# A change to a kernel

A Trainium2 kernel in raw Bass. Each change is traced through the code before it is run; then its result is given, and at the end why.

## The inputs

From the reference program:

~~~python
D_MODEL = 1024
BATCH = 1
SEQ = 256
DEPTH = 2
N_MIXERS = 2
D_FF = 2816
HG_HEADS = 8
HG_KEY = D_MODEL // HG_HEADS
HG_VAL = D_MODEL // HG_HEADS
HG_CHUNK = 64
FOX_HEADS = 16
FOX_HEAD_DIM = D_MODEL // FOX_HEADS
Q_BLOCK = 128
N_HG_LAYERS = (DEPTH + 1) // 2
N_FOX_LAYERS = DEPTH // 2
EPS = 1e-6
MASK_VALUE = -1e30
MIN_GATE = 1e-30
N_MEM = 256
N_MIXERS_2 = 3
HEAD_DIM = 64
MIX_HEADS = 12
MIX_WIDTH = MIX_HEADS * HEAD_DIM
XA_HEADS = 4
XA_WIDTH = XA_HEADS * HEAD_DIM
OUT_IN = MIX_WIDTH + XA_WIDTH
ROPE_THETA = 500000.0
ROT_DIM = HEAD_DIM // 4
LN_EPS = 1e-5
RMS_EPS = 1e-6
DEEPNORM_ALPHA = (2.0 * DEPTH) ** 0.25
DEEPNORM_BETA = (8.0 * DEPTH) ** -0.25
NSA_KV_HEADS = 4
NSA_GROUP = MIX_HEADS // NSA_KV_HEADS
NSA_KV_WIDTH = NSA_KV_HEADS * HEAD_DIM
CMP_LEN = 32
CMP_STRIDE = 16
CMP_HIDDEN = 128
SEL_BLOCK = 64
SEL_TOPK = 16
WINDOW = 512
NSA_QBLOCK = 32
NSA_IN = MIX_WIDTH + 6 * NSA_KV_WIDTH + 3 * MIX_HEADS + XA_WIDTH
MLA_Q_RANK = 256
MLA_KV_RANK = 128
def setup_inputs(seed=0):
    out = dict(first_inputs(seed))
    for name, value in second_inputs(seed + 1).items():
        if name != "x":
            out[name + "_2"] = value
    return out
def setup_inputs(seed=0):
    import zlib
    import numpy as np
    out = dict(_drawn_inputs(seed))
    spreads = {}
    factors = {'fox_q_norm_g': 6.041,
     'fox_k_norm_g': 5.54,
     'nsa_cmp_pe_2': 7.529,
     'mla_q_norm_2': 8.0,
     'mla_kv_norm_2': 8.0,
     'moe_b_grp_2': 8.0,
     'moe_b_exp_2': 8.0}
    for name, (base, spread) in spreads.items():
        noise = np.random.default_rng([zlib.crc32(name.encode()), seed]).standard_normal(out[name].shape)
        drawn = base * np.exp(spread * noise) if base else spread * noise
        out[name] = __import__('jax').numpy.asarray(drawn.astype(out[name].dtype))
    for name, factor in factors.items():
        out[name] = (out[name] * factor).astype(out[name].dtype)
    return out
~~~

## The kernel

This version passes the check below. Parts that the changes do not touch are left out, as marked.

~~~python
from contextlib import ExitStack
import numpy as np
import concourse.bass as bass
from concourse import mybir
F32 = mybir.dt.float32
F32R = mybir.dt.float32r
BF16 = mybir.dt.bfloat16
I32 = mybir.dt.int32
U32 = mybir.dt.uint32
ALU = mybir.AluOpType
ACT = mybir.ActivationFunctionType
X_AXIS = mybir.AxisListType.X
ds = bass.ds
P = 128
D = 1024
KD = D // P
T = 256
TT = T // P
FF = 2816
HG_H, HG_CHUNK = 8, 64
FOX_H, HD = 16, 64
NSA_H, NSA_KV, GROUP = 12, 4, 3
N_CMP, CMP_STRIDE, CMP_LEN = 15, 16, 32
XA_H = 4
MLA_H, MLA_K, MLA_NOPE, MLA_ROPE = 12, 96, 64, 32
# ... lines 26 to 34 left out
ARENA = 17408
NSA_ROT, NSA_THETA = 16, 500000.0
MLA_THETA = 10000.0
C_IDENT, C_ONES, C_EPS, C_LNEPS = 0, 128, 256, 257
C_ROTN, C_ROTM = 258, 386
C_CAUSAL = 514
C_CMPADD, C_CMPMUL = 898, 928
C_LEVEL = 958
C_RESET = C_LEVEL + 1024
C_INVN, C_INVM = C_RESET + 256, C_RESET + 257
# ... lines 45 to 51 left out
def constants():
# ... lines 53 to 56 left out
    for first, half, at in [(0, 8, C_ROTN), (64, 8, C_ROTN), (64, 16, C_ROTM)]:
# ... lines 58 to 66 left out
    for n in range(7):
        L = 1 << n
# ... lines 69 to 74 left out
    for first in (0, 64):
# ... lines 76 to 89 left out
    def inc(self, ins):
        ins.then_inc(self.sem, 1)
        self.n += 1
        return self.n
    def wait(self, eng, n=None):
        eng.wait_ge(self.sem, self.n if n is None else n)
# ... lines 96 to 101 left out
    def plan(self, dmas):
        n = len(self.targets)
        self.landed[n % SLOTS] += 16 * dmas
        self.targets.append(self.landed[n % SLOTS])
        return n
# ... lines 107 to 114 left out
        self.psum = psum
# ... lines 116 to 118 left out
    def plan(self, *names):
        for name in names:
            b = len(self.number) % 4
            self.own[b] += 1
            self.plan_by(name, self.ready[b], self.own[b])
# ... lines 124 to 128 left out
    def claim(self, pe, name):
        n = self.number[name]
        if n >= 4:
            pe.wait_ge(self.free[n % 4], n // 4)
        return self.at(name)
    def filled(self, ins, name):
        ins.then_inc(self.ready[self.number[name] % 4], 1)
    def wait(self, eng, name):
        eng.wait_ge(*self.done_at[name])
        return self.at(name)
    def read(self, ins, name):
        ins.then_inc(self.free[self.number[name] % 4], 1)
    def release(self, eng, name):
        eng.sem_inc(self.free[self.number[name] % 4], 1)
    def wait_read(self, eng, name):
        n = self.number[name]
        eng.wait_ge(self.free[n % 4], n // 4 + 1)
R_NORM, R_LB, R_HGN, R_LNG, R_LNB, R_FQ, R_FK, R_MQ, R_MKV, N_ROWS = 0, 48, 56, 57, 89, 121, 122, 123, 125, 126
class Core:
    def __init__(self, ctx, nc, a):
# ... lines 149 to 171 left out
        with ExitStack() as split:
            split.enter_context(nc.sbuf_tensor("before_units", [P, ARENA + 4 * KD * T], F32))
            self.more_units = split.enter_context(nc.sbuf_tensor("more_units", [P, 2, 2, 2 * T], F32))
        self.arena = f32("arena", [P, ARENA])
        self.wide = f32("wide", [P, 2, KD, T])
# ... lines 177 to 184 left out
        self.plan = f32("moe_plan", [1, 2], I32)
# ... lines 186 to 192 left out
        self.psum = ctx.enter_context(nc.psum_tensor("banks", [P, 8, 512], F32))
        self.acc = self.psum[:, 0:4, :].rearrange("p b (h t) -> p (b h) t", h=2)
        self.banks = Banks(ctx, nc, self.psum)
# ... lines 196 to 235 left out
        self.act_seq, self.dve_seq, self.pool_seq = Counted(s("act_seq")), Counted(s("dve_seq")), Counted(s("pool_seq"))
# ... lines 237 to 255 left out
    def keep_busy(self, pe, out, n, cols=512):
        for _ in range(n):
            pe.matmul(out[:, 0:cols], self.zeros[:, 0:P], self.zeros[:, 0:cols], start=True, stop=True, skip_group_check=True)
    def const(self, at, n, p=P):
        return self.c[0:p, at:at + n]
    @property
    def ident(self):
# ... lines 263 to 266 left out
class Start:
    def __init__(self, k):
        self.k = k
        self.fill = k.ring.plan(1)
        self.rows = k.cat.rearrange("p k t -> p (k t)")[:, 0:P]
        self.pe_rows = k.cat.rearrange("p k t -> p (k t)")[0:32, P:2 * P]
# ... lines 273 to 284 left out
        for at, n, src in [
            (R_NORM, 48, a["norm_g"].rearrange("l n (k p) -> (l n k) p", p=P)),
            (R_LB, 8, a["hg_lb_logits"].rearrange("l (k p) -> (l k) p", p=P)),
            (R_HGN, 1, a["hg_out_norm_g"]),
            (R_LNG, 32, a["ln_g_2"].rearrange("l n (k p) -> (l n k) p", p=P)),
            (R_LNB, 32, a["ln_b_2"].rearrange("l n (k p) -> (l n k) p", p=P)),
# ... lines 291 to 294 left out
        for half in (0, HD):
# ... lines 296 to 303 left out
        for dst, src in k.small_loads():
# ... lines 305 to 321 left out
    def dve(self, dve):
        k, b = self.k, self.k.banks
        for q in range(4):
            src = b.wait(dve, f"x{q}")
            ins = dve.tensor_copy(k.x[:, 2 * q:2 * q + 2, :].rearrange("p k t -> p (k t)"), src)
# ... lines 327 to 339 left out
        self.k, self.row, self.i, self.turn, self.first = k, row, k.norms, k.x_turns, k.xn_tiles
# ... lines 341 to 359 left out
        src = k.banks.wait(act, f"norm{self.i}")[:, 0:T]
# ... lines 361 to 372 left out
class Ffn:
# ... lines 374 to 377 left out
        self.j0, self.split, self.norm, self.turn = k.steps, k.splits, k.norms, k.x_turns
# ... lines 379 to 392 left out
        k, r, half = self.k, self.k.ring, self.body // 2
# ... lines 394 to 422 left out
        half = slice(part * KD * P, (part + 1) * KD * P)
# ... lines 424 to 509 left out
        k, at = self.k, (part * KD + kk) * P
# ... lines 511 to 613 left out
    def dve_input(self, dve):
        k = self.k
        for c in range(4):
            if not self.j0 and c == 2:
                self.dve_first_gate(dve)
            for kk in (2 * c, 2 * c + 1):
                dve.wait_ge(k.xs_hi, self.hi0 + kk + 1)
                ins = dve.scalar_tensor_tensor(out=k.x_lo[:, kk], in0=k.x[:, kk], scalar=self.gain(kk),
# ... lines 622 to 727 left out
class Mixer:
    block_fill = None
    following = None
    def plan_blocks(self, blocks, per_fill=3):
        self.block_fill = self.block_fill or {}
        for at in range(0, len(blocks), per_fill):
            some = blocks[at:at + per_fill]
            n = self.k.ring.plan(len(some))
            for i, (name, src) in enumerate(some):
                self.block_fill[name] = (n, i, src)
    def sp_blocks(self, eng, names=None):
        k, last = self.k, None
        for n, i, src in [self.block_fill[name] for name in names or self.block_fill]:
# ... lines 741 to 746 left out
    def block(self, name):
        n, i, src = self.block_fill[name]
        width = src.shape[1]
        return n, self.k.ring.slot(n)[:, i * 2048:i * 2048 + KD * width].rearrange("p (k n) -> p k n", k=KD)
# ... lines 751 to 754 left out
    def plan_pieces(self, fill, w, cols, per):
        k, made = self.k, []
        for kk in range(0, KD, per):
            made.append(k.n_pieces)
            self.piece_list.append((k.n_pieces, fill, w[:, kk:kk + per, cols]))
            k.n_pieces += 1
        return made
    def plan_columns(self, name, source, parts):
        fill, w = source
        self.jobs[name] = [(self.plan_pieces(fill, w, slice(at, at + n), 4), n, to) for at, n, to in parts]
        self.plan_done([name], name)
    def plan_rows(self, names, fill, w, width):
        self.jobs[names[0]] = (self.plan_pieces(fill, w, slice(0, width), min(KD, PIECE // width)), width)
        self.plan_done(names, names[0])
    def plan_done(self, banks, job):
        k = self.k
        for name in banks:
            k.banks.plan_by(name, k.piece_used, PIECES + k.n_pieces)
        self.job_end[job] = len(self.piece_list)
    def plan_split(self):
        self.piece_list, self.jobs, self.job_end, self.act_at, self.dve_at = [], {}, {}, 0, 0
# ... lines 776 to 787 left out
    def pe_tile(self, pe, out, made, n, x, split=None):
        for i, m in enumerate(made):
            per = KD // len(made)
            hi, lo = self.piece_parts(m, per, n)
            pe.wait_ge(self.k.piece_lo, m + 1)
            for j in range(per):
                kk = i * per + j
                if split is not None and kk % 2 == 0:
                    pe.wait_ge(self.k.xs_lo, 4 * split + kk // 2 + 1)
                last = self.pe_three(pe, out, (hi[:, j], lo[:, j]), (x[0][:, kk], x[1][:, kk]), kk == 0, kk == KD - 1)
            last.then_inc(self.k.piece_used, 1)
    def pe_columns(self, pe, name, split=None):
        k = self.k
        out = k.banks.claim(pe, name)
        for made, n, to in self.jobs[name]:
            self.pe_tile(pe, out[0:n, to:to + T], made, n, (k.half[1], k.half[0]), split)
    def pe_rows(self, pe, names):
        k = self.k
        made, width = self.jobs[names[0]]
        per = KD // len(made)
        banks = [k.banks.claim(pe, name) for name in names]
        outs = [banks[0][:, 0:width], banks[1][:, 0:width] if len(names) == 2 else banks[0][:, width:2 * width]]
        assert len(names) == 2 or len(made) == 1
        for i, m in enumerate(made):
            hi, lo = self.piece_parts(m, per, width)
            pe.wait_ge(k.piece_lo, m + 1)
            for t in range(TT):
                tok = slice(t * P, (t + 1) * P)
                for j in range(per):
                    kk = i * per + j
                    last = self.pe_three(pe, outs[t], (k.half[1][:, kk, tok], k.half[0][:, kk, tok]), (hi[:, j], lo[:, j]),
                                         kk == 0, kk == KD - 1)
            last.then_inc(k.piece_used, 1)
    def ahead(self, job):
        return min(self.job_end[job] + PIECES, self.in_pieces)
    def act_pieces(self, act, upto):
        k = self.k
        end = self.job_end[upto] if isinstance(upto, str) else upto
        while self.act_at < end:
            m, fill, raw = self.piece_list[self.act_at]
            if self.act_at == 0 or self.piece_list[self.act_at - 1][1] != fill:
                k.ring.wait_full(act, fill)
            act.wait_ge(k.piece_used, m + 1)
            act.activation(self.piece_parts(m, raw.shape[1], raw.shape[2])[0], raw, ACT.Copy).then_inc(k.piece_hi, 1)
            self.act_at += 1
    def dve_pieces(self, dve, upto):
        k = self.k
        end = self.job_end[upto] if isinstance(upto, str) else upto
        while self.dve_at < end:
            m, fill, raw = self.piece_list[self.dve_at]
# ... lines 838 to 879 left out
    def plan_out_pieces(self):
# ... lines 881 to 884 left out
        for n, half in self.out_order:
            fill = self.out_fills[n // 4]
# ... lines 887 to 896 left out
        for half, n in enumerate(self.out_fills):
# ... lines 898 to 903 left out
        for n, half in self.out_order:
# ... lines 905 to 916 left out
    def dve_out(self, dve, scale=1.0):
# ... lines 918 to 932 left out
class Hgrn2(Mixer):
    STEPS, PER_STEP = 16, 2
    def __init__(self, k, norm):
# ... lines 936 to 953 left out
        ar = k.arena
# ... lines 955 to 959 left out
        self.decay, at = [self.f], 5 * 2048
# ... lines 961 to 971 left out
        for half, n in enumerate(self.v_fills):
# ... lines 973 to 979 left out
    def step_banks(self, level, group):
        psum = self.k.psum
# ... lines 982 to 1024 left out
        for half in range(2):
# ... lines 1026 to 1090 left out
        src = b.wait(act, "hg_n")[0:HG_H, 0:T]
        b.read(act.activation(self.root, src, ACT.Sqrt, bias=k.const(C_EPS, 1, HG_H), scale=1.0 / P), "hg_n")
# ... lines 1093 to 1095 left out
    def dve_step(self, dve, i):
        k, seq = self.k, self.k.dve_seq
        level, group = i // 2 - 1, i % 2
        hs, ms = slice(4 * group, 4 * group + 4), slice(8 * group, 8 * group + 8)
        src = self.step_banks(level, group)
# ... lines 1101 to 1108 left out
        if level < 6:
# ... lines 1110 to 1112 left out
            keys, queries, ahead, behind = flat(self.kk, 0), flat(self.q, 1), decay(1), decay(0)
        else:
            keys, queries = self.kk[:, hs, 0:L], self.q[:, hs, T - L:T]
            ahead, behind = by[:, :, 0, 1:2].to_broadcast([P, 4, L]), by[:, :, 1, 0:1].to_broadcast([P, 4, L])
# ... lines 1117 to 1124 left out
        to = self.score[:, ms].rearrange("p m (b a l) -> p m b a l", a=2, l=L)[:, :, :, 1, :]
# ... lines 1126 to 1129 left out
        k, b, seq = self.k, self.k.banks, self.k.dve_seq
        dve.wait_ge(k.const_ready, 16)
        l, w, r = k.param[:, R_LB:R_LB + 8], k.lb_e[:], k.lb_r[:]
        for ins in (lambda: dve.tensor_tensor(w, l, l, ALU.subtract),
                    lambda: dve.tensor_scalar(w, w, 1.0, None, ALU.add),
                    lambda: dve.reciprocal(r, w),
                    lambda: dve.tensor_tensor(r, w, r, ALU.mult),
                    lambda: dve.tensor_tensor(k.lb[:], r, r, ALU.subtract),
                    lambda: dve.tensor_scalar(k.omlb[:], k.lb[:], -1.0, 1.0, ALU.mult, ALU.add)):
# ... lines 1139 to 1178 left out
class Attention(Mixer):
    TURN_LAG, COPY_LAG, VALUE_LAG, DEEP = 2, 3, 3, 4
# ... lines 1181 to 1195 left out
    def causal_unit(self, head, queries, keys, values, scale, gate=None, first=True, bias=None):
# ... lines 1197 to 1200 left out
        return dict(head=head, scores=scores, n=(P, T), masks=[k.const(C_CAUSAL + 256, P), k.const(C_CAUSAL + 128, T)], scale=scale,
                    gate=gate, values=values, spans=(T, P), blocks=((0, T), (1, 0), (1, P)), first=first)
    def full_unit(self, head, queries, keys, values, scale):
        k = self.k
        return dict(head=head, scores=[[(queries[:, t * P:(t + 1) * P], keys)] for t in range(TT)], n=(T, T),
                    masks=[k.const(C_CAUSAL, T)] * TT, scale=scale, gate=None, values=values, spans=(T, T),
                    blocks=((0, T), (1, 0), (0, T + P), (1, P)), first=True)
# ... lines 1208 to 1219 left out
    def pe_score(self, pe, i):
        k, pair = self.k, self.pairs[i]
        outs = [k.banks.claim(pe, f"{self.name}_s{i}_{half}") for half in range(2)]
        last = [None, None]
        for t, at, n in self.tiles(pair[0]):
# ... lines 1225 to 1229 left out
        for half in range(2):
# ... lines 1231 to 1236 left out
        for half in range(2):
# ... lines 1238 to 1244 left out
    def pe_value(self, pe, j):
        k, pair, g = self.k, self.pairs[j], self.u0 + j
# ... lines 1247 to 1253 left out
        at = 0
# ... lines 1255 to 1315 left out
    def dve_score(self, dve, i):
# ... lines 1317 to 1320 left out
        for half, u in enumerate(self.pairs[i]):
            name = f"{self.name}_s{i}_{half}"
            src = k.banks.wait(dve, name)
            for t, at, w in self.tiles(u):
                ins = dve.tensor_tensor_reduce(self.pr[i % self.DEEP][:, half, at:at + w], src[:, at:at + w], u["masks"][t], -u["scale"],
                                               -NEG_BIG, ALU.add, ALU.min, k.att_cols[:, 0, c, t, half:half + 1])
            k.banks.read(ins, name)
    def dve_weight(self, dve, j):
        k, seq, pair, g = self.k, self.k.dve_seq, self.pairs[j], self.u0 + j
# ... lines 1330 to 1339 left out
        for t, at, w in self.tiles(pair[0]):
            e = self.pr[j % self.DEEP][:, :, at:at + w]
            ins = dve.tensor_tensor(e, e, weight[:, t].unsqueeze(2).to_broadcast([P, 2, w]), ALU.mult)
# ... lines 1343 to 1347 left out
        src = k.psum[:, 2 + q % 2, :].rearrange("p (m t) -> p m t", m=2)
# ... lines 1349 to 1351 left out
class Fox(Attention):
    def __init__(self, k, norm):
        self.k, self.norm = k, norm
        a, ar, b = k.a, k.arena, k.banks
# ... lines 1356 to 1386 left out
        for h in range(FOX_H):
            pair, half = divmod(h, 2)
# ... lines 1389 to 1392 left out
    def sp(self, eng):
        k = self.k
        self.sp_blocks(eng)
        for half, n in enumerate(self.v_fills):
# ... lines 1397 to 1402 left out
        for half in range(2):
            for row, to, src in ((0, self.bq, self.c_hi), (1, self.bq, self.c_lo), (32, self.bk, self.n_hi), (33, self.bk, self.n_lo)):
                row += half * HD
                eng.dma_start(to[row:row + 1].bitcast(F32), src[half:FOX_H:2, :].bitcast(F32)).then_inc(self.bias_rows, 16)
# ... lines 1407 to 1436 left out
        for half in range(2):
# ... lines 1438 to 1444 left out
    def act(self, act):
        k, b = self.k, self.k.banks
        act.wait_ge(k.small_ready, k.small_all)
        act.activation(k.wz_split[:, 0], k.wz[:], ACT.Copy).then_inc(self.wz_ready, 1)
# ... lines 1449 to 1451 left out
        def root(kind):
            act.wait_ge(self.sq_used, 4 if kind == "k" else 8)
            act.activation(self.roots[kind], self.sums[kind], ACT.Sqrt, bias=k.const(C_EPS, 1, FOX_H), scale=1.0 / HD).then_inc(self.root_ready, 1)
        self.act_pieces(act, "fox_k0")
        for name in self.names:
# ... lines 1457 to 1476 left out
            if name == "fox_q1":
# ... lines 1478 to 1480 left out
                act.activation(self.ez, self.ez, ACT.Exp, scale=-1.0).then_inc(self.z_step, 1)
            if name == "fox_q2":
                act.wait_ge(self.z_step, 3)
                act.activation(self.ez, self.ez, ACT.Ln, bias=k.const(C_ONES, 1, FOX_H)).then_inc(self.z_step, 1)
        self.act_units(act)
        self.act_out(act)
    def dve(self, dve):
        k, b, seq = self.k, self.k.banks, self.k.dve_seq
# ... lines 1489 to 1492 left out
        def norm(kind):
            to, row = (self.kk, R_FK) if kind == "k" else (self.q, R_FQ)
# ... lines 1495 to 1501 left out
        def rroot(kind):
            dve.wait_ge(self.root_ready, 1 if kind == "k" else 2)
            dve.reciprocal(self.roots[kind], self.roots[kind]).then_inc(self.rroot_ready, 1)
        self.dve_pieces(dve, "fox_k0")
        src = b.wait(dve, "fox_z")[0:FOX_H, 0:T]
        dve.tensor_scalar(self.zb, src, k.bf[0:FOX_H, 0:1], None, ALU.add).then_inc(self.z_step, 1)
        dve.wait_ge(self.z_step, 1)
        b.release(dve, "fox_z")
        for name in self.names:
# ... lines 1511 to 1515 left out
            if name == "fox_q3":
# ... lines 1517 to 1521 left out
                dve.tensor_tensor_scan(self.cc, k.const(C_CAUSAL, T, FOX_H), self.ez, 0.0, ALU.add, ALU.add).then_inc(self.c_ready, 1)
# ... lines 1523 to 1534 left out
        k, seq = self.k, self.k.pool_seq
# ... lines 1536 to 1539 left out
        for half in range(2):
# ... lines 1541 to 1544 left out
class Rope:
# ... lines 1546 to 1550 left out
        self.angle, self.turns, self.half = (k.arena[:, n * 512:(n + 1) * 512].rearrange("p (r t) -> p r t", r=2) for n in range(3))
        self.reduced = k.s("rope_reduced")
    def act(self, act):
# ... lines 1554 to 1556 left out
        act.activation(self.half, self.angle, ACT.Sin, scale=0.5).then_inc(self.sined, 1)
    def dve(self, dve):
        k, seq = self.k, self.k.dve_seq
# ... lines 1560 to 1563 left out
        for r, col in ((0, C_INVN), (1, C_INVM)):
# ... lines 1565 to 1579 left out
        dve.tensor_scalar(k.rope[:, 0], self.half, -2.0, 1.0, ALU.mult, ALU.add).then_inc(k.rope_ready, 1)
class LayerNorm:
    def __init__(self, k, row, memory=None):
        self.k, self.row, self.i, self.memory = k, row, k.layer_norms, memory
        k.layer_norms += 1
        self.before = k.x_turns
# ... lines 1586 to 1615 left out
    def act(self, act):
# ... lines 1617 to 1623 left out
        src = b.wait(act, f"ln_v{i}")[:, 0:T]
# ... lines 1625 to 1628 left out
        for c in range(3):
            act.wait_ge(k.ln_scaled, 4 * i + c + 1)
            for kk in (2 * c, 2 * c + 1):
                g, bb = self.affine(kk)
                ins = act.activation(k.x[:, kk], k.xn[:, kk], ACT.Identity, scale=g, bias=bb)
            ins.then_inc(k.x_ready, 1)
    def affine(self, kk):
        return (self.k.param[:, at + self.row * KD + kk:at + self.row * KD + kk + 1] for at in (R_LNG, R_LNB))
    def dve(self, dve):
# ... lines 1638 to 1640 left out
        total = b.wait(dve, f"ln_m{i}")[:, 0:T].unsqueeze(1).to_broadcast([P, 2, T])
        for c in range(4):
            cs = slice(2 * c, 2 * c + 2)
            dve.scalar_tensor_tensor(out=k.xn[:, cs], in0=total, scalar=-1.0 / D, in1=k.x[:, cs],
                                     op0=ALU.mult, op1=ALU.add).then_inc(k.ln_centred, 1)
# ... lines 1646 to 1650 left out
        dve.reciprocal(k.rstd[:], k.std[:]).then_inc(k.ln_rstd, 1)
        dve.wait_ge(k.ln_rstd, i + 1)
        for c in range(4):
            cs = slice(2 * c, 2 * c + 2)
            dve.tensor_tensor(k.xn[:, cs], k.xn[:, cs], k.rstd[:].unsqueeze(1).to_broadcast([P, 2, T]), ALU.mult).then_inc(k.ln_scaled, 1)
        dve.wait_ge(k.ln_scaled, 4 * i + 4)
        for kk in (KD - 2, KD - 1):
            g, bb = self.affine(kk)
            dve.tensor_scalar(k.x[:, kk], k.xn[:, kk], g, bb, ALU.mult, ALU.add).then_inc(k.ln_last, 1)
# ... lines 1660 to 1663 left out
class MemoryRows:
# ... lines 1665 to 1667 left out
        self.xq, self.mk, self.mv, self.mem_t = (cut(a, n) for a, n in zip(at, (2, 2, 2, 8)))
        self.fill = k.ring.plan(2)
# ... lines 1670 to 1680 left out
    def pe_turned(self, pe):
        k, b, name = self.k, self.k.banks, self.name
        k.ring.wait_full(pe, self.fill)
# ... lines 1684 to 1710 left out
    def act_products(self, act):
        k, b, name = self.k, self.k.banks, self.name
        for part, to in (("mk", self.mk), ("mv", self.mv)):
            src = b.wait(act, f"{name}_{part}").rearrange("p (k t) -> p k t", k=2)
            b.read(act.activation(to, src, ACT.Copy), f"{name}_{part}")
        act.sem_inc(k.ring.free[self.fill % SLOTS], 1)
class Memory(Attention):
    def memory_units(self):
        m, units = self.memory, []
        for h in range(XA_H):
            pair, half = divmod(h, 2)
# ... lines 1722 to 1730 left out
    def dve_rotate(self, dve, name, raw, out, cos, sin, shape):
        k, b, seq = self.k, self.k.banks, self.k.dve_seq
        wide = lambda t: t.unsqueeze(1).to_broadcast(list(shape))
        rot = b.wait(dve, name + "_r")[raw.start_partition():raw.start_partition() + shape[0], 0:shape[1] * shape[2]]
        rot = rot.rearrange("p (m n) -> p m n", m=shape[1])
        seq.inc(dve.tensor_tensor(out, rot, wide(sin), ALU.mult))
        first = seq.n
        seq.inc(dve.tensor_tensor(raw, raw, wide(cos), ALU.mult))
        seq.wait(dve)
        b.read(dve.tensor_tensor(out, out, raw, ALU.add), name + "_r")
class Nsa(Memory):
    def __init__(self, k):
        self.k, self.rope = k, Rope(k)
        a, ar, b = k.a, k.arena, k.banks
        w = a["nsa_w_in_2"][0]
        offs = dict(q0=0, q1=256, q2=512, kc=768, vc=1024, ks=1280, vs=1536, kw=1792, vw=2048)
        col = lambda at, n=256: w[:, at:at + n]
        cut = lambda at, p, *s: ar[:p, at:at + int(np.prod(s))].rearrange(
            "p (a b) -> p a b", a=s[0])
        self.q, self.ks, self.kw = cut(0, P, 6, T), cut(1536, P, 4, T), cut(2560, P, 4, T)
        self.kc2, self.vc2 = cut(3584, P, NSA_KV + 1, T), cut(4864, P, NSA_KV + 1, T)
        self.vs, self.vw = cut(6144, P, 2, T), cut(8704, P, 2, T)
        self.kc, self.vc, self.ks_once, self.kw_once = (cut(10240 + n * 512, P, 2, T) for n in range(4))
# ... lines 1754 to 1759 stand in the diff
        self.gates, self.pe_bias = cut(8448, P, 2, 36), ar[:, 8520:8522]
        self.cmax, self.csum = cut(8528, P, TT, NSA_H), cut(8552, P, TT, NSA_H)
        heads = lambda at, p, n, m: ar[:p, at:at + n * m].rearrange("p (h n) -> p h n", h=n)
# ... lines 1763 to 1772 stand in the diff
        columns("kc")
        columns("vc")
        self.rotated = ["ks", "kw", "q0", "q1", "q2"]
        for i, n in enumerate(self.rotated):
            columns(n)
            if i:
                b.plan("nsa_" + self.rotated[i - 1] + "_r")
            if n == "kw":
                self.plan_rows(["nsa_vs0", "nsa_vs1"], *self.block("vs"), 256)
                self.plan_rows(["nsa_vw0", "nsa_vw1"], *self.block("vw"), 256)
# ... lines 1783 to 1798 stand in the diff
            for j, keys, v in ((1, self.ks, self.vs), (2, self.kw, self.vw)):
                for half in range(2):
                    h = 2 * pair + half
                    at, vcol = slice(half * HD, (half + 1) * HD), slice(h // GROUP * HD, (h // GROUP + 1) * HD)
                    units.append(self.causal_unit(h, self.q[at, pair], keys[at, h // GROUP], [v[:, m, vcol] for m in range(TT)], HD ** -0.5,
                                                  gate=self.gates[:, :, 6 * pair + j:6 * pair + j + 4:3], first=False))
        self.plan_units("nsa", units + self.memory_units(), ar[:, 10240:12288])
    def sp(self, eng):
        k = self.k
        self.memory.sp(eng)
# ... lines 1809 to 1820 left out
        for n, once, keys in (("ks", self.ks_once, self.ks), ("kw", self.kw_once, self.kw)):
            k.banks.wait_read(eng, f"nsa_{n}_r")
            for j in range(2):
                for half in range(2):
                    eng.dma_start(keys[half * HD:(half + 1) * HD, j:NSA_KV:2], once[j * HD:(j + 1) * HD]).then_inc(self.keys_placed, 16)
        self.sp_out(eng)
    def pe(self, pe):
# ... lines 1828 to 1844 left out
        def compressed():
# ... lines 1846 to 1853 left out
            pe.wait_ge(self.vc_spread, GROUP + 1)
            spread = self.hid_v.rearrange("p h n -> p (h n)")
            pe.matmul(out[:, 0:HD], spread[:, 0:P], k.cmp_w2[:, 1], start=True, stop=True)
            last = pe.matmul(out[0:HD, HD:2 * HD], spread[:, P:P + HD], k.cmp_w2[:, 1], start=True, stop=True)
            b.filled(last, "nsa_vcmp")
        for i, name in enumerate(self.rotated):
            self.pe_columns(pe, "nsa_" + name)
            if i:
                self.rotate(pe, i - 1)
            if name == "kw":
                self.pe_rows(pe, ["nsa_vs0", "nsa_vs1"])
                self.pe_rows(pe, ["nsa_vw0", "nsa_vw1"])
# ... lines 1866 to 1887 stand in the diff
        self.pe_out(pe)
    def pe_after_score(self, pe, step):
        k = self.k
        if step != 1:
            return
        pe.wait_ge(self.cmp_ready, 1)
        for t in range(TT):
            rows = self.pc[:, t].rearrange("p h n -> p (h n)")
            pe.transpose(k.psum[:, 2, t * P:(t + 1) * P], rows[:, 0:P], k.ident)
            last = pe.transpose(k.psum[0:HD, 2, T + t * P:T + (t + 1) * P], rows[:, P:P + HD], k.ident)
# ... lines 1898 to 1914 left out
    def act(self, act):
# ... lines 1916 to 1922 left out
        two = lambda t: t.rearrange("p (m t) -> p m t", m=2)
        for name, once in (("nsa_kc", self.kc), ("nsa_vc", self.vc)):
            self.act_pieces(act, self.ahead(name))
            b.read(act.activation(once, two(b.wait(act, name)), ACT.Copy), name)
        for i, name in enumerate(self.rotated):
            self.act_pieces(act, self.ahead("nsa_" + name))
            if i >= 3:
                b.wait_read(act, "nsa_" + self.rotated[i - 3] + "_r")
            b.read(act.activation(self.raw[i % 3], two(b.wait(act, "nsa_" + name)), ACT.Copy), "nsa_" + name)
            if name == "kw":
                for n, to in (("vs", self.vs), ("vw", self.vw)):
                    self.act_pieces(act, self.ahead(f"nsa_{n}0"))
                    for t in range(TT):
                        src = b.wait(act, f"nsa_{n}{t}")[:, 0:T]
                        b.read(act.activation(to[:, t], src, ACT.Copy), f"nsa_{n}{t}")
                for v, n in enumerate(("nsa_hk", "nsa_hv")):
                    act.wait_ge(self.pe_ready, v + 1)
                    src = b.at(n)[:, 0:4 * N_CMP].rearrange("p (h n) -> p h n", h=4)
                    act.activation(self.hid[v], src, ACT.Silu, bias=self.pe_bias[:, v:v + 1]).then_inc(self.hid_ready, 1)
                    act.wait_ge(self.hid_ready, v + 1)
                    b.release(act, n)
                self.release(act, self.w1_fill)
# ... lines 1945 to 1958 stand in the diff
        if step != 2:
            return
        k = self.k
        act.wait_ge(self.cmp_turned, 1)
        act.activation(self.pc_t[:, 0:T], k.psum[:, 2, 0:T], ACT.Copy).then_inc(self.cmp_turned, 1)
        act.activation(self.pc_t[0:HD, T:2 * T], k.psum[0:HD, 2, T:2 * T], ACT.Copy).then_inc(self.cmp_turned, 1)
    def dve(self, dve):
        k, b = self.k, self.k.banks
        self.rope.dve(dve)
# ... lines 1968 to 1975 stand in the diff
                self.dve_rotate(dve, "nsa_" + name, self.raw[i % 3], outs[i], cos, sin, (P, 2, T))
            if job == "vw0":
                for v, name in enumerate(("nsa_hk", "nsa_hv")):
# ... lines 1979 to 1986 stand in the diff
                    dve.tensor_tensor(to, src[0:p, at:at + HD].unsqueeze(1).to_broadcast([p, n, HD]),
# ... lines 1988 to 2014 stand in the diff
        dve.wait_ge(self.cmp_exped, 1)
        seq.inc(dve.tensor_tensor(pc, pc, mask(C_CMPMUL), ALU.mult))
        seq.wait(dve)
        seq.inc(dve.tensor_reduce(self.csum, pc, X_AXIS, ALU.add))
        seq.wait(dve)
# ... lines 2020 to 2026 stand in the diff
        dve.tensor_tensor(pc, pc, col(self.csum), ALU.mult).then_inc(self.cmp_ready, 1)
    def pool(self, pool):
        k = self.k
        pool.wait_ge(k.x_ready, 4 * self.turn)
        for v, to in enumerate((self.kc2, self.vc2)):
# ... lines 2032 to 2037 stand in the diff
        for g in range(GROUP):
            pool.tensor_copy(self.hid_v.rearrange("p (h g) n -> p h g n", g=GROUP)[:, :, g, 0:N_CMP], self.hid[1]).then_inc(self.vc_spread, 1)
class Mla(Memory):
    def __init__(self, k, memory):
        self.k = k
        a, ar, b = k.a, k.arena, k.banks
        cut = lambda at, p, *s: ar[:p, at:at + int(np.prod(s))].rearrange("p (a b) -> p a b", a=s[0])
        self.q, self.kk, self.v = cut(0, P, MLA_H, T), cut(3072, P, MLA_H, T), cut(6144, P, TT, MLA_H * HD)
        self.cq, self.ckv = cut(7680, P, 2, T), ar[:, 8192:8192 + T]
        self.kr_raw, self.kr = cut(8448, MLA_K, 1, T), cut(8704, MLA_K, 1, T)
        self.raw = [cut(8960 + n * 512, MLA_K, 2, T) for n in range(3)]
        self.std = cut(10496, P, 2, T)
        self.memory = memory
# ... lines 2051 to 2084 left out
    def pe(self, pe):
# ... lines 2086 to 2094 left out
        rot = k.c[0:MLA_K, C_ROTM:C_ROTM + MLA_K]
# ... lines 2096 to 2128 left out
    def act(self, act):
# ... lines 2130 to 2133 left out
        src = b.wait(act, "mla_cq").rearrange("p (m t) -> p m t", m=2)
# ... lines 2135 to 2138 left out
        act.activation(self.kr_raw[:, 0], src[0:MLA_K, T:2 * T], ACT.Copy).then_inc(self.kr_copied, 1)
# ... lines 2140 to 2143 left out
        act.activation(self.std[:, 0], src[:, 0:T], ACT.Sqrt, bias=k.const(C_EPS, 1), scale=1.0 / 256).then_inc(self.std_ready, 1)
        act.activation(self.std[:, 1], src[:, T:2 * T], ACT.Sqrt, bias=k.const(C_EPS, 1), scale=1.0 / P).then_inc(self.std_ready, 1)
# ... lines 2146 to 2161 left out
    def dve(self, dve):
        k, b = self.k, self.k.banks
        cos, sin = k.rope[0:MLA_K, 0, 1, :], k.rope[0:MLA_K, 1, 1, :]
# ... lines 2165 to 2168 left out
        for out, src, row, std in ((self.cq[:, 0], cq[:, 0:T], R_MQ, 0), (self.cq[:, 1], cq[:, T:2 * T], R_MQ + 1, 0),
                                   (self.ckv, ckv[:, 0:T], R_MKV, 1)):
            if row != R_MQ + 1:
                dve.reciprocal(self.std[:, std], self.std[:, std]).then_inc(self.rstd_ready, 1)
# ... lines 2173 to 2185 left out
    def pool(self, pool):
        pool.wait_ge(self.kr_ready, 1)
        pool.tensor_copy(self.kk[HD:MLA_K], self.kr[HD:MLA_K].to_broadcast([MLA_ROPE, MLA_H, T])).then_inc(self.kr_placed, 1)
class Moe:
    GROUPS, SLOTS_N, STEPS, TURN = G_N, G_N + 1, 2 * E_G, 2 * E_G + 1
    def __init__(self, k, layer, norm):
# ... lines 2192 to 2206 left out
        sq, wide = flat(k.sq[:]), flat(k.wide[:, 1])
# ... lines 2208 to 2278 left out
    def pe(self, pe):
# ... lines 2280 to 2311 left out
        pe.wait_ge(sem["gates"], self.layer + 1)
# ... lines 2313 to 2329 left out
    def pe_gather(self, pe, slot, c):
        k, b = self.k, self.k.banks
        first = isinstance(slot, int)
# ... lines 2333 to 2533 left out
    def dve_route(self, dve):
# ... lines 2535 to 2543 left out
        top, total, top_e, two, both = self.cols[0:5]
        wide = lambda t: t.to_broadcast([P, TT, 4])
# ... lines 2546 to 2688 left out
def make_stages(k, stages):
    a = k.a
    made = []
# ... lines 2692 to 2718 left out
def build(nc, a, stages=99):
    with ExitStack() as ctx:
        k = Core(ctx, nc, a)
        start = Start(k)
        made = make_stages(k, stages)
        finish = Finish(k)
        block = ctx.enter_context(nc.Block())
# ... lines 2726 to 2774 left out
~~~

## The check

Each version is built for the chip and then run in the instruction-level simulator with its race detector on. The run must end, and the outputs must be finite and agree with the reference within bounds. A version can fail by a data race, a semaphore race, a deadlock, NaN or inf, wrong values, a read of memory that it has not written, or a refusal by the build. The simulator fills memory that was never written with NaN and refuses most reads of bytes that still belong to an earlier tile. The race detector takes semaphore waits and drains, with what follows from them, as order. Queue order serves between TensorE's matmuls and transposes, except in the row-tile case below; on another engine it does not order a compute instruction's write after an earlier compute instruction's read, whatever the distance. It also counts as data races, when nothing orders them, two engines on one PSUM bank and 32-partition quadrant, reads included; two matmuls from different row tiles of one tiling mode into one bank and quadrant; and two Pool instructions in which different Q7 cores both read or both write the same 16 partitions, the cores being counted from each operand's start partition. A wait on an engine's compute instruction covers its earlier compute instructions. Most reads of SBUF or PSUM bytes last written under another tensor's name are refused, padding included.

## Change 1, to the kernel above

~~~diff
--- before.py
+++ after.py
@@ -1754,6 +1754,8 @@
         self.raw = [cut(12544 + n * 512, P, 2, T) for n in range(3)]
         self.hid = [cut(14080 + n * 64, P, 4, N_CMP) for n in range(2)]
         self.kcmp, self.kcmp_raw = cut(14208, P, 4, N_CMP), cut(14272, P, 4, N_CMP)
+        self.kcmp_pairs = ar[:, 8576:8704].rearrange("p (h e n) -> p h e n", h=4, e=2)
+        self.gate_t = ar[0:36, 5568:5824]
         self.memory = MemoryRows(k, 0, "nsa", (6656, 7168, 7680, 8192))
         self.memory.plan_turned()
         self.memory.plan_products()
@@ -1763,10 +1765,10 @@
         self.vc_low, self.vc_high = heads(3584, P, 8, HD), heads(4096, HD, 4, HD)
         self.pc = ar[:, 4352:4864].rearrange("p (t h n) -> p t h n", t=TT, n=16)
         self.pc_t, self.hid_v = ar[:, 4864:5376], heads(5376, P, NSA_H, 16)
-        self.first, self.then = ("kc", "vc", "ks", "kw", "vs", "vw"), ("q0", "q1", "q2", "xq", "gt")
+        self.first, self.then = ("kc", "vc", "ks", "kw", "vs", "vw"), ("q0", "q1", "q2", "gt", "xq")
         self.plan_blocks([(n, col(offs[n])) for n in self.first])
         self.w1_fill = k.ring.plan(1)
-        self.plan_blocks([(n, col(offs[n])) for n in self.then[:3]] + [("xq", col(2340)), ("gt", col(2304, 36))])
+        self.plan_blocks([(n, col(offs[n])) for n in self.then[:3]] + [("gt", col(2304, 36)), ("xq", col(2340))])
         self.plan_out("nsa", a["w_out_2"][0])
         self.plan_split()
         columns = lambda n: self.plan_columns("nsa_" + n, self.block(n), [(0, P, 0), (P, P, T)])
@@ -1783,16 +1785,19 @@
                 b.plan("nsa_hk", "nsa_hv")
             if n == "q1":
                 b.plan("nsa_kcmp", "nsa_vcmp")
+        fill, w = self.block("gt")
+        self.jobs["nsa_gt"] = [(self.plan_pieces(fill, w, slice(0, 36), KD), 36, 0)]
+        self.plan_done(["nsa_gt"], "nsa_gt")
         b.plan("nsa_kcmp_r", "nsa_q2_r")
         columns("xq")
-        b.plan("nsa_cs0", "nsa_cs1")
-        self.plan_rows(["nsa_gt"], *self.block("gt"), 36)
+        b.plan("nsa_gt_r", "nsa_cs")
         self.plan_out_pieces()
         s = lambda n: k.s("nsa_" + n)
         self.cat_ready, self.pe_ready, self.hid_ready = s("cat"), s("pe"), s("hid")
         self.pe_placed, self.pe_cleared = s("pe_placed"), s("pe_cleared")
         self.pairs_placed, self.keys_placed = s("pairs_placed"), s("keys_placed")
         self.vc_spread, self.vc_ready = s("vc_spread"), s("vc_ready")
+        self.kcmp_low = s("kcmp_low")
         self.cmp_shifted, self.cmp_exped, self.cmp_ready, self.cmp_turned = s("cmp_shifted"), s("cmp_exped"), s("cmp_ready"), s("cmp_turned")
         units = []
         for pair in range(NSA_H // 2):
@@ -1866,22 +1871,32 @@
                 hidden()
             if name == "q1":
                 compressed()
-        k.keep_busy(pe, k.psum[:, 0, :], 16)
+        self.pe_columns(pe, "nsa_gt")
         self.pe_rotate(pe, "nsa_kcmp", flat(self.kcmp_raw), k.const(C_ROTN, P), (P, 4 * N_CMP))
         self.rotate(pe, len(self.rotated) - 1)
-        self.pe_columns(pe, "nsa_xq")
+        xq, split = b.claim(pe, "nsa_xq"), (k.half[1], k.half[0])
+        made, n, to = self.jobs["nsa_xq"][0]
+        self.pe_tile(pe, xq[0:n, to:to + T], made, n, split)
+        b.wait_read(pe, "nsa_gt")
+        out = b.claim(pe, "nsa_gt_r")
+        for t in range(TT):
+            last = pe.transpose(out[:, t * 36:(t + 1) * 36], self.gate_t[:, t * P:(t + 1) * P], k.ident[0:36, 0:36])
+        b.filled(last, "nsa_gt_r")
+        pe.wait_ge(self.kcmp_low, 1)
         b.wait_read(pe, "nsa_kcmp_r")
         b.wait_read(pe, "nsa_q2_r")
-        for half in range(2):
-            out, at = b.claim(pe, f"nsa_cs{half}"), slice(half * HD, (half + 1) * HD)
-            for t in range(TT):
-                for pair in range(NSA_H // 2):
-                    col = (t * NSA_H // 2 + pair) * 16
-                    last = pe.matmul(out[:, col:col + N_CMP], self.q[at, pair, t * P:(t + 1) * P], self.kcmp[at, (2 * pair + half) // GROUP],
-                                     start=True, stop=True)
-            b.filled(last, f"nsa_cs{half}")
-        self.pe_rows(pe, ["nsa_gt"])
-        b.wait_read(pe, "nsa_gt")
+        out = b.claim(pe, "nsa_cs")
+        for t in range(TT):
+            for pair in range(NSA_H // 2):
+                col = (t * NSA_H // 2 + pair) * 32
+                low, high = (2 * ((2 * pair + half) // GROUP) + half for half in range(2))
+                keys = self.kcmp_pairs.rearrange("p h e n -> p (h e) n")[:, low:high + 1:high - low]
+                last = pe.matmul(out[:, col:col + 32].rearrange("p (e n) -> p e n", e=2), self.q[:, pair, t * P:(t + 1) * P], keys,
+                                 start=True, stop=True)
+        b.filled(last, "nsa_cs")
+        made, n, to = self.jobs["nsa_xq"][1]
+        self.pe_tile(pe, xq[0:n, to:to + T], made, n, split)
+        b.wait_read(pe, "nsa_xq")
         pe.wait_ge(self.vc_ready, 2)
         pe.wait_ge(self.keys_placed, 128)
         self.pe_units(pe)
@@ -1945,14 +1960,15 @@
             if name == "q1":
                 src = b.wait(act, "nsa_kcmp")[:, 0:4 * N_CMP].rearrange("p (h n) -> p h n", h=4)
                 b.read(act.activation(self.kcmp_raw, src, ACT.Copy), "nsa_kcmp")
-        self.act_pieces(act, self.ahead("nsa_xq"))
-        b.read(act.activation(self.memory.xq, two(b.wait(act, "nsa_xq")), ACT.Copy), "nsa_xq")
-        self.act_pieces(act, "nsa_gt")
-        src = two(b.wait(act, "nsa_gt")[:, 0:72])
-        b.read(act.activation(self.gates, src, ACT.Sigmoid), "nsa_gt")
+        self.act_pieces(act, self.ahead("nsa_gt"))
+        b.read(act.activation(self.gate_t, b.wait(act, "nsa_gt")[0:36, 0:T], ACT.Copy), "nsa_gt")
+        self.act_pieces(act, "nsa_xq")
+        src = two(b.wait(act, "nsa_gt_r")[:, 0:72])
+        b.read(act.activation(self.gates, src, ACT.Exp, scale=-1.0), "nsa_gt_r")
         act.wait_ge(self.cmp_shifted, 1)
         pc = self.pc[:, :, 0:NSA_H, 0:N_CMP]
         act.activation(pc, pc, ACT.Exp).then_inc(self.cmp_exped, 1)
+        b.read(act.activation(self.memory.xq, two(b.wait(act, "nsa_xq")), ACT.Copy), "nsa_xq")
         self.act_units(act)
         self.act_out(act)
     def act_before(self, act, step):
@@ -1968,8 +1984,8 @@
         self.dve_input(dve, k.x)
         cos, sin = k.rope[:, 0, 0, :], k.rope[:, 1, 0, :]
         outs = [self.ks_once, self.kw_once] + [self.q[:, 2 * n:2 * n + 2] for n in range(3)]
-        after = dict(zip(("kw", "q0", "q1", "q2", "xq"), enumerate(self.rotated)))
-        for job in ("kc", "vc", "ks", "kw", "vs0", "vw0", "q0", "q1", "q2", "xq", "gt"):
+        after = dict(zip(("kw", "q0", "q1", "q2", "gt"), enumerate(self.rotated)))
+        for job in ("kc", "vc", "ks", "kw", "vs0", "vw0", "q0", "q1", "q2", "gt", "xq"):
             self.dve_pieces(dve, self.ahead("nsa_" + job))
             if job in after:
                 i, name = after[job]
@@ -1979,8 +1995,6 @@
                     src = b.wait(dve, name)
                     dve.tensor_copy(self.pe_bias[:, v:v + 1], src[:, 4 * N_CMP:4 * N_CMP + 1]).then_inc(self.pe_ready, 1)
             if job == "q2":
-                ends = slice(CMP_LEN - 1, T, CMP_STRIDE)
-                self.dve_rotate(dve, "nsa_kcmp", self.kcmp_raw, self.kcmp, cos[:, ends], sin[:, ends], (P, 4, N_CMP))
                 src = b.wait(dve, "nsa_vcmp")
                 for at, p, to in ((0, P, self.vc_low), (HD, HD, self.vc_high)):
                     n = to.shape[1]
@@ -1988,27 +2002,41 @@
                                       k.const(C_ROWHEAD, n, p).unsqueeze(2).to_broadcast([p, n, HD]), ALU.mult).then_inc(self.vc_ready, 1)
                 dve.wait_ge(self.vc_ready, 2)
                 b.release(dve, "nsa_vcmp")
+                self.dve_keys(dve, cos, sin)
         self.dve_compressed(dve)
         self.dve_units(dve)
         self.dve_out(dve, ALPHA)
+    def dve_keys(self, dve, cos, sin):
+        b, seq, ends = self.k.banks, self.k.dve_seq, slice(CMP_LEN - 1, T, CMP_STRIDE)
+        wide = lambda t: t[:, ends].unsqueeze(1).to_broadcast([P, 4, N_CMP])
+        rot = b.wait(dve, "nsa_kcmp_r")[:, 0:4 * N_CMP].rearrange("p (m n) -> p m n", m=4)
+        seq.inc(dve.tensor_tensor(self.kcmp, rot, wide(sin), ALU.mult))
+        seq.inc(dve.tensor_tensor(self.kcmp_raw, self.kcmp_raw, wide(cos), ALU.mult))
+        seq.wait(dve)
+        dve.wait_ge(self.pe_cleared, 3)
+        put = lambda at, half: dve.tensor_tensor(self.kcmp_pairs[at, :, half, 0:N_CMP], self.kcmp[at], self.kcmp_raw[at], ALU.add)
+        put(slice(0, HD), 0).then_inc(self.kcmp_low, 1)
+        b.read(put(slice(HD, P), 1), "nsa_kcmp_r")
     def dve_compressed(self, dve):
         k, b, seq = self.k, self.k.banks, self.k.dve_seq
         pc, shape = self.pc[:, :, 0:NSA_H, 0:N_CMP], [P, TT, NSA_H, N_CMP]
         mask = lambda at: k.const(at, TT * N_CMP).rearrange("p (t n) -> p t n", t=TT).unsqueeze(2).to_broadcast(shape)
         col = lambda c: c.unsqueeze(3).to_broadcast(shape)
         seq.inc(dve.memset(self.pc, 0.0))
+        b.wait_read(dve, "nsa_gt_r")
+        seq.inc(dve.tensor_scalar(self.gates, self.gates, 1.0, 3.0e38, ALU.add, ALU.min))
         seq.wait(dve)
-        for half in range(2):
-            src = b.wait(dve, f"nsa_cs{half}")[:, 0:TT * NSA_H * 8].rearrange("p (t h n) -> p t h n", t=TT, n=16)[:, :, :, 0:N_CMP]
-            for t in range(TT):
-                add = k.const(C_CMPADD + t * N_CMP, N_CMP).unsqueeze(1).to_broadcast([P, NSA_H // 2, N_CMP])
-                ins = dve.scalar_tensor_tensor(out=self.pc[:, t, half:NSA_H:2, 0:N_CMP], in0=src[:, t], scalar=HD ** -0.5, in1=add,
-                                               op0=ALU.mult, op1=ALU.add)
-                if t == 0:
-                    seq.inc(ins)
-            b.read(ins, f"nsa_cs{half}")
+        seq.inc(dve.reciprocal(self.gates, self.gates))
+        src = b.wait(dve, "nsa_cs")[:, 0:TT * NSA_H * 16].rearrange("p (t h n) -> p t h n", t=TT, n=16)[:, :, :, 0:N_CMP]
+        for t in range(TT):
+            add = k.const(C_CMPADD + t * N_CMP, N_CMP).unsqueeze(1).to_broadcast([P, NSA_H, N_CMP])
+            ins = dve.scalar_tensor_tensor(out=self.pc[:, t, 0:NSA_H, 0:N_CMP], in0=src[:, t], scalar=HD ** -0.5, in1=add,
+                                           op0=ALU.mult, op1=ALU.add)
+            if t == 0:
+                seq.inc(ins)
+        b.read(ins, "nsa_cs")
         seq.wait(dve)
-        b.wait_read(dve, "nsa_cs1")
+        b.wait_read(dve, "nsa_cs")
         seq.inc(dve.tensor_reduce(self.cmax, pc, X_AXIS, ALU.max))
         seq.wait(dve)
         dve.tensor_tensor(pc, pc, col(self.cmax), ALU.subtract).then_inc(self.cmp_shifted, 1)
@@ -2020,7 +2048,6 @@
         seq.inc(dve.tensor_scalar(self.csum, self.csum, 1e-30, None, ALU.max))
         seq.wait(dve)
         seq.inc(dve.reciprocal(self.csum, self.csum))
-        b.wait_read(dve, "nsa_gt")
         seq.wait(dve)
         seq.inc(dve.tensor_tensor(self.csum, self.csum, self.gates[:, :, 0:3 * NSA_H:3], ALU.mult))
         seq.wait(dve)
@@ -2032,6 +2059,7 @@
             pool.memset(to[:, NSA_KV], 0.0).then_inc(self.pe_cleared, 1)
             pool.wait_ge(self.pe_cleared, v + 1)
             pool.tensor_copy(to[:, NSA_KV, 0:32:2], k.pe_cols[:, v * 16:(v + 1) * 16]).then_inc(self.pe_placed, 1)
+        pool.memset(self.kcmp_pairs, 0.0).then_inc(self.pe_cleared, 1)
         pool.wait_ge(self.hid_ready, 2)
         pool.memset(self.hid_v, 0.0).then_inc(self.vc_spread, 1)
         pool.wait_ge(self.vc_spread, 1)
~~~

### Trace

1. The diff, hunk by hunk.
 - Two arena views are new: `kcmp_pairs` at columns 8576:8704 and `gate_t` on 36 partitions at 5568:5824.
 - `gt` moves before `xq` in `then` and in the block fills.
 - Banks: `nsa_gt` becomes one 36-row column job, then `nsa_kcmp_r`, `nsa_q2_r`, `nsa_xq`, `nsa_gt_r`, `nsa_cs`. Semaphore `kcmp_low` is new.
 - PE: the `keep_busy` filler goes. `xq` is split round the gate transposes and the merged K=128 score matmuls.
 - ACT: gate copy, Exp instead of Sigmoid, and `xq` copied last.
 - DVE: new job order, `dve_keys`, and reworked `dve_compressed`.
 - Pool: a memset of `kcmp_pairs`, a third increment of `pe_cleared`.

2. Space of `gate_t`. `hid_v` takes 5376 + 12*16 = 5568, so the view begins at its end. `vc2` is `cut(4864, P, 5, T)`, 4864 to 6144, so `gate_t` lies on old `vc2`. Its readers are the PE products behind `nsa_hv`. ACT waits `pe_ready` 2, which DVE raises after waiting for that bank, before ACT later writes `gate_t`. The overlap is closed by that wait.

3. Neighbours of `kcmp_pairs`. `gates` is 8448..8520, `pe_bias` 8520..8522, `cmax` 8528..8552, `csum` 8552..8576. The view has 4*2*16 = 128 columns, 8576..8704, and `vw` begins at 8704. Among these small views it fits exactly. Another view remains: `MemoryRows(k, 0, "nsa", (6656, 7168, 7680, 8192))` cuts `xq, mk, mv, mem_t` with `(2, 2, 2, 8)`. `xq`, `mk` and `mv` are each two rows of T=256, since `act_products` copies a `k=2` rearranged bank into `mk` and `mv`, and the offsets step by 512. `mem_t` therefore takes 8*256 = 2048 columns, 8192..10240, ending where `kc` starts. The whole of `kcmp_pairs` lies in `mem_t`.

4. Bank slots. Call `nsa_gt` number n. `kcmp_r` is n+1, `q2_r` n+2, `xq` n+3, `gt_r` n+4, `cs` n+5. `gt_r` reuses the `gt` bank after `wait_read(pe, "nsa_gt")`. `cs` reuses `kcmp_r` after its read. `xq` holds its own bank while open, and no unit bank is claimed before `b.wait_read(pe, "nsa_xq")`. The two halves of `xq` use partitions 128 wide at columns 0:256 and 256:512. If the second tile's start clears bits of the first, the first is already complete and is not added to again; the PSUM page says bits are cleared, not data. This is sound.

5. Could the DVE and PE stall on each other? In job `q2` DVE first splits pieces up to `ahead("nsa_q2")`, which reaches PIECES beyond the end and so covers the single `gt` piece. PE can thus finish `nsa_gt` and turn `kcmp_raw`. DVE then runs `dve_keys`, raises `kcmp_low` to 1 and reads `kcmp_r`. In job `gt` it rotates `q2`. Both precede the PE waits before `nsa_cs`. ACT reads `gt_r` after all `xq` pieces; the value of PIECES is left out, so that the last piece does not need the second `xq` tile is not shown, though piece m waits only for a piece PIECES back. No cycle appears in what is printed.

6. The score operands. For pair 0, heads 0 and 1 both have key head 0: low=0, high=1, slice 0:2:1. For pair 1, heads 2 and 3 have key heads 0 and 1: low=0, high=3, slice 0:4:3 gives 0 and 3. For pair 5, key heads 3 and 3: low=6, high=7. The output reaches (6+5)*32+32 = 384 columns of 512. Every high row must be zero in an even `e` slot and every low row in an odd slot, since K=128 sums both. The DVE writes only the diagonal halves, so correctness rests on the Pool zeros surviving until here.

7. The gates. exp(-z), plus 1, limited to 3.0e38, then reciprocal, gives the sigmoid. `b.wait_read(dve, "nsa_gt_r")` precedes the add. The add is waited before the reciprocal, and later `seq.wait` calls cover the reciprocal before use. ALU forms are ordinary.

8. When does the new memset run? The Pool lines are `pool.wait_ge(k.x_ready, 4 * self.turn)`, then for v=0 and 1 a memset, `wait_ge(self.pe_cleared, v + 1)` and a small copy, then `pool.memset(self.kcmp_pairs, 0.0)`. `pe_cleared` values 1 and 2 are the Pool's own. The first wait on later Nsa work, `pool.wait_ge(self.hid_ready, 2)`, comes after the memset. Only the previous stage's x turn, then, stands before it.

9. Do the `mem_t` accesses precede that turn? Banks for the turned memory rows and products are planned in the Nsa constructor, directly before `columns("kc")`. PE transposes the rows, ACT fills `mem_t`, and PE multiplies it into `mk` and `mv`. The exact calls in Nsa.pe and Nsa.act are left out. The printed claims run in bank order, putting them ahead of `kc`, after the previous stage's planned banks. Nothing printed makes an `x_ready` increment wait for `nsa_mk` or `nsa_mv`. The Pool memset has no `banks.wait_read` on those products and no wait on `cat_ready` or a ring.

10. Does any old early writer share this exposure? `pe_bias` waits for `nsa_hk`, a later PE bank. `gates`, `vw` and `csum` are written after input jobs. The old Pool memsets touch `kc2` and `vc2` column 4, within 3584..6144 and outside `mem_t`. The old key buffers `kcmp` and `kcmp_raw` lie at 14208 and above. The new memset is the only early write into 8192..10240. The overview skill page states that engines run in parallel and synchronise only through semaphores.

11. Consequence. If Pool is first, ACT's fill of `mem_t` overwrites the zeros and step 6 adds foreign rows. If Pool falls between the fill and the products, memory keys and values are damaged. The DVE's `wait_ge(self.pe_cleared, 3)` orders only Pool before DVE, not Pool against PE reads or ACT writes of `mem_t`. The pair stays unordered even on a lucky timing.

12. Weighing: banks, gates and piece flow hold as printed. The Pool memset against the `mem_t` fill and product reads is an unordered access to the same bytes, which the detector should report before values are compared. Wrong values are the second form of the same fault. The remaining doubt is the left-out call sites of the memory products. The forecast is a data race.

Verdict before the run: it fails with a data race (chance of passing: 17 in 100).

### Result

The version failed with a data race.

~~~text
RaceCondition: Single-core race (core 0)
WRITE(arena) without proper synchronization with prior op WRITE(arena) which is Activation instruction #614, but this WRITE is only synchronized with Activation instructions through #613.
Prior Instruction I-2128 : ACT Activation wait:S[bank_ready_3]>=10 out=[dt.float32@arena_set+8192:[[17408, 128], [1, 512]]] in=[dt.float32@banks_set+3584:[[4096, 128], [1, 512]], 0, 1, 0] func=ActivationFunctionType.Copy  update:S[bank_free_3]++1
Current Instruction I-7262 :  PL Memset out=[dt.float32@arena_set+8576:[[17408, 128], [1, 128]]] mode=Const constant=0  update:S[nsa_pe_cleared]++1
~~~

## Trying a fix

Step 9 found this. ACT instruction #614 (I-2128) copies 512 columns from 8192, inside `mem_t`; the Pool memset I-7262 writes 128 columns from 8576, synchronized only through #613. The zeroing must follow both fill and product reads, and `hid_ready` at 2 likely orders both.

~~~diff
--- before.py
+++ after.py
@@ -2060,6 +2060,6 @@
             pool.wait_ge(self.pe_cleared, v + 1)
             pool.tensor_copy(to[:, NSA_KV, 0:32:2], k.pe_cols[:, v * 16:(v + 1) * 16]).then_inc(self.pe_placed, 1)
+        pool.wait_ge(self.hid_ready, 2)
         pool.memset(self.kcmp_pairs, 0.0).then_inc(self.pe_cleared, 1)
-        pool.wait_ge(self.hid_ready, 2)
         pool.memset(self.hid_v, 0.0).then_inc(self.vc_spread, 1)
         pool.wait_ge(self.vc_spread, 1)
~~~

`hid_ready` at 2 follows ACT's wait for `pe_ready`, which DVE raises after the `nsa_hk` and `nsa_hv` banks. The planned bank order puts the memory products and the fill before those. DVE needs `pe_cleared` 3 only in job `q2`, after its own `pe_ready` increments, so no cycle appears. The left-out call sites, and a second fault in the split `xq` or the merged scores, remain as risks; a pass is likelier. Chance of passing: 82 in 100.

The patched version passed the check.

The pass confirms that the `hid_ready` wait orders the zeroing behind the `mem_t` accesses, and the patch cures the fault; the patched version was not run on a chip. That the memory calls precede this wait rested on left-out lines. The memset now also waits for the two hidden layers, more order than the products need. Waiting on banks `nsa_mk` and `nsa_mv` before the memset is another candidate, not run.

## Why change 1 failed

The rule is that a write and another engine's access to the same bytes need waits or drains that order one after the other, and the check's message applies it. The Trainium skill's architecture page calls unsynchronised concurrent access to the same memory a real hazard, so a chip could lose the zeros or damage memory rows (not run). Before the change, the printed Pool writes ahead of the `hid_ready` wait touched only `kc2` and `vc2`, outside `mem_t`.

The trace in hindsight. The forecast was right. Steps 3, 8 and 9 decided it, and they hold. Step 9 rested on left-out call sites in the PE and ACT methods; the message settles the doubt for the ACT fill, while the product reads were not reported separately. Step 5 leaned on the unprinted value of PIECES. The patched version keeps the gate, bank and piece flow of steps 4, 5 and 7, so the simulator finds no stall or wrong value there. The wrong-value outcomes in step 11 are not run.

To carry over. When a change adds a write to a new view in a shared arena, compare its column range with every other view, helper-made ones included, and find the waits or drains that order it against the accesses of each view that it overlaps.
